# A change to a kernel

A Trainium2 kernel in Tile. Each change is traced through the code before it is run; then its result is given, and at the end why.

## The inputs

From the reference program:

~~~python
D_MODEL = 2048
BATCH = 1
SEQ = 512
DEPTH = 1
HEAD_DIM = 64
N_FOX_HEADS = 16
N_DIL_HEADS = 16
FOX_WIDTH = N_FOX_HEADS * HEAD_DIM
DIL_WIDTH = N_DIL_HEADS * HEAD_DIM
MIX_WIDTH = FOX_WIDTH + DIL_WIDTH
ROPE_THETA = 500000.0
ROPE_DIM = HEAD_DIM // 4
DILATED_PAIRS = ((128, 1), (512, 4), (2048, 16))
Q_BLOCK = 128
PEER_HEADS = 8
PEER_N_KEYS = 128
PEER_N_EXPERTS = PEER_N_KEYS * PEER_N_KEYS
PEER_KEY_DIM = 256
PEER_HALF = PEER_KEY_DIM // 2
PEER_TOPK = 16
PEER_TOKEN_BLOCK = 128
RMS_EPS = 1e-6
IN_COLS = 3 * FOX_WIDTH + N_FOX_HEADS + 3 * DIL_WIDTH
kernel_name = 'hybrid_fox_dilated_peer_block'
_drawn_inputs = setup_inputs
def setup_inputs(seed: int = 0) -> dict:
    key = jax.random.key(seed)
    ks = jax.random.split(key, 16)
    f32 = jnp.float32
    x = jax.random.normal(ks[0], (BATCH, SEQ, D_MODEL), f32)
    attn_norm_gain = 1.0 + 0.02 * jax.random.normal(ks[1], (DEPTH, D_MODEL), f32)
    w_in = jax.random.normal(ks[2], (DEPTH, D_MODEL, IN_COLS), f32) * D_MODEL ** -0.5
    forget_bias = jax.random.uniform(ks[3], (DEPTH, N_FOX_HEADS), f32, 1.0, 6.0)
    fox_out_gain = 1.0 + 0.02 * jax.random.normal(ks[4], (DEPTH, FOX_WIDTH), f32)
    dil_out_gain = 1.0 + 0.02 * jax.random.normal(ks[5], (DEPTH, DIL_WIDTH), f32)
    w_out = jax.random.normal(ks[6], (DEPTH, MIX_WIDTH, D_MODEL), f32) * MIX_WIDTH ** -0.5
    ffn_norm_gain = 1.0 + 0.02 * jax.random.normal(ks[7], (DEPTH, D_MODEL), f32)
    peer_query = jax.random.normal(ks[8], (DEPTH, D_MODEL, PEER_HEADS * PEER_KEY_DIM), f32) * D_MODEL ** -0.5
    peer_sub_keys = jax.random.normal(ks[9], (DEPTH, PEER_HEADS, 2, PEER_N_KEYS, PEER_HALF), f32) * PEER_HALF ** -0.5
    peer_down = jax.random.normal(ks[10], (DEPTH, PEER_N_EXPERTS, D_MODEL), f32) * D_MODEL ** -0.5
    peer_up = jax.random.normal(ks[11], (DEPTH, PEER_N_EXPERTS, D_MODEL), f32) * (PEER_HEADS * PEER_TOPK) ** -0.5
    final_norm_gain = 1.0 + 0.02 * jax.random.normal(ks[12], (D_MODEL,), f32)
    return {'x': x, 'attn_norm_gain': attn_norm_gain, 'w_in': w_in, 'forget_bias': forget_bias,
            'fox_out_gain': fox_out_gain, 'dil_out_gain': dil_out_gain, 'w_out': w_out,
            'ffn_norm_gain': ffn_norm_gain, 'peer_query': peer_query, 'peer_sub_keys': peer_sub_keys,
            'peer_down': peer_down, 'peer_up': peer_up, 'final_norm_gain': final_norm_gain}
def setup_inputs(seed=0):
    import zlib
    import numpy as np
    out = dict(_drawn_inputs(seed))
    spreads = {}
    factors = {'fox_out_gain': 17.021,
     'dil_out_gain': 16.622,
     'ffn_norm_gain': 32.107,
     'final_norm_gain': 8.471}
    for name, (base, spread) in spreads.items():
        noise = np.random.default_rng([zlib.crc32(name.encode()), seed]).standard_normal(out[name].shape)
        drawn = base * np.exp(spread * noise) if base else spread * noise
        out[name] = __import__('jax').numpy.asarray(drawn.astype(out[name].dtype))
    for name, factor in factors.items():
        out[name] = (out[name] * factor).astype(out[name].dtype)
    return out
~~~

## The kernel

This version passes the check below.

~~~python
from contextlib import ExitStack
import concourse.bass as bass
import concourse.tile as tile
from concourse import mybir
from concourse.masks import make_identity
from concourse._compat import with_exitstack
F32 = mybir.dt.float32
F32R = mybir.dt.float32r
I32 = mybir.dt.int32
U32 = mybir.dt.uint32
AF = mybir.ActivationFunctionType
ALU = mybir.AluOpType
AX = mybir.AxisListType
PSUM = bass.MemoryType.PSUM
DRAM = bass.MemoryType.DRAM
P = 128
S = 512
NB = S // P
D = 2048
NK = D // P
HD = 64
NH = 16
W = NH * HD
EPS = 1e-6
NEG = -3.0e38
PH = 8
TK = 16
HK = PH * TK
NE1 = 128
NEXP = NE1 * NE1
GC = 32
ND = 352
NDB = -(-ND // P)
NGC = ND // GC
NTC = S // GC
GB = NB - 1
NE = 32
EB = GB - 1
E0 = P - NE
ER = P // NE
EH = 128 // ER
HOLD = 10
SPILL = 18
PACE = mybir.DependencyInfo(mybir.DependencyClass.Sync, mybir.DependencyReason.SCHED_ONLY)
CAND = [(0, 1, 16), (1, 1, 8), (2, 1, 5), (3, 1, 4), (4, 1, 3), (5, 3, 2), (8, 8, 1)]
NCAND = sum(n * m for _, n, m in CAND)
@with_exitstack
def peer_block(ctx, tc, x, x_t, w_qk, w_v, w_fg, w_o, w_pq, sub_keys, down_t, down, up_t, up,
               gains, fox_bias, ffn_row, fin_row, cos_t, sin_t, dil_mask, fox_mask, out, dbg=None):
    nc = tc.nc
    dbg = dbg or {}
    V, A, PE, G, DMA = nc.vector, nc.scalar, nc.tensor, nc.gpsimd, nc.sync
    const = ctx.enter_context(tc.tile_pool(name="const", bufs=1))
    wts = ctx.enter_context(tc.tile_pool(name="wts", bufs=1))
    dram = ctx.enter_context(tc.tile_pool(name="scratch", bufs=1, space=DRAM))
    small = ctx.enter_context(tc.tile_pool(name="small", bufs=1))
    ident = const.tile([P, P], F32, name="ident")
    make_identity(nc, ident)
    gn = const.tile([P, 3 * NK], F32, name="gn")
    DMA.dma_start(gn, gains)
    mhalf = const.tile([P, NB], F32, name="mhalf")
    G.memset(mhalf, -0.5)
    ahead = []
    def fetch(src, pool):
        raw = pool.tile([P, 1024], F32, tag="raw", name="raw", bufs=3)
        DMA.dma_start(raw, src)
        return raw
    def load_split(src, lo_on=None, pool=None, bufs=2):
        pool = pool or wts
        raw = ahead.pop(0) if ahead else fetch(src, pool)
        if isinstance(raw, tuple):
            return raw
        hi = pool.tile([P, 1024], F32R, tag="hi", name="hi", bufs=bufs)
        lo = pool.tile([P, 1024], F32R, tag="lo", name="lo", bufs=bufs)
        A.activation(hi, raw, AF.Copy)
        (lo_on or V).tensor_tensor(lo, raw, hi.bitcast(F32), ALU.subtract)
        return hi, lo
    def mm3(ps, a, b, first, last):
        PE.matmul(ps, a[1], b[0], start=first, stop=False)
        PE.matmul(ps, a[0], b[1], start=False, stop=False)
        return PE.matmul(ps, a[0], b[0], start=False, stop=last)
    def rstd_of(ss, n, name, width=NB):
        m = small.tile([P, NB], F32, tag="ms", name=f"ms_{name}", bufs=2)
        V.tensor_scalar(m[:, :width], ss, 1.0 / n, EPS, ALU.mult, ALU.add)
        r = small.tile([P, NB], F32, tag="rstd", name=f"rstd_{name}", bufs=2)
        G.tensor_tensor(r[:, :width], m[:, :width], mhalf[:, :width], ALU.pow)
        return r
    def diag_of(r, t, name):
        d = small.tile([P, P], F32, tag="diag", name=f"diag_{name}{t}", bufs=4)
        V.tensor_scalar(d, ident, r[:, t:t + 1], None, ALU.mult)
        return d
    act = tc.tile_pool(name="act", bufs=1)
    act_p = act.__enter__()
    xn = [act_p.tile([P, NK, S], F32R, name=f"xn{i}") for i in range(2)]
    def split_gain(dst, k, ps, gain):
        A.activation(dst[0][:, k, :], ps, AF.Copy, scale=gain)
        V.scalar_tensor_tensor(dst[1][:, k, :], ps, gain, dst[0][:, k, :].bitcast(F32), ALU.mult, ALU.subtract)
    ps_cm = tc.tile_pool(name="ps_a", bufs=1, space=PSUM)
    psa = ps_cm.__enter__()
    def bank(tag, name):
        return psa.tile([P, S], F32, tag=tag, name=name, bufs={"mm": 4, "s": 3, "o": 1}[tag])
    wf = wts.tile([P, NK, NH], F32, tag="raw", name="wf", bufs=3)
    DMA.dma_start(wf, w_fg)
    def dil_bank(n, name):
        return bank("mm", name)
    def fox_bank(n, name):
        return bank(("s", "s", "s", "o")[n % 4], name)
    with tc.tile_pool(name="xin", bufs=1, side="right") as xp:
        ones = xp.tile([P, P], F32, name="ones")
        G.memset(ones, 1.0)
        rps = bank("s", "rps")
        for t in range(NB):
            xx = xp.tile([P, D], F32, tag="x", name=f"x{t}", bufs=4)
            DMA.dma_start(xx, x[t * P:(t + 1) * P])
            junk = xp.tile([P, D], F32, name="junk", bufs=1)
            ss = xp.tile([P, 1], F32, name=f"ss{t}")
            A.activation(junk, xx, AF.Square, accum_out=ss)
            dg = diag_of(rstd_of(ss, D, f"x{t}", 1), 0, f"x{t}")
            PE.matmul(rps[:, t * P:(t + 1) * P], ones, dg, start=True, stop=True)
        xt = []
        for q in range(4):
            xx = xp.tile([P, 4, S], F32, name=f"xt{q}")
            DMA.dma_start(xx, x_t[:, q * 4:(q + 1) * 4])
            xt.append(xx)
            if q < 2:
                ahead.append(fetch(w_v[0, q], wts))
        rb = xp.tile([P, S], F32, name="rb")
        A.copy(rb, rps)
        ahead.append(load_split(None))
        ahead.insert(0, ahead.pop())
        for k in range(NK):
            xx = xt[k // 4][:, k % 4]
            (G if k % 2 else V).tensor_tensor(xx, xx, rb, ALU.mult)
            A.activation(xn[0][:, k], xx, AF.Copy, scale=gn[:, k:k + 1])
            V.scalar_tensor_tensor(xn[1][:, k], xx, gn[:, k:k + 1], xn[0][:, k].bitcast(F32), ALU.mult, ALU.subtract)
    mix_cm = tc.tile_pool(name="mixed", bufs=1, side="right")
    mix_p = mix_cm.__enter__()
    mixed = mix_p.tile([P, NB, D], F32, name="mixed")
    aug_d = dram.tile([NH, 6, 2, S], F32, name="aug_d")
    with tc.tile_pool(name="heads", bufs=1, side="right") as hp_:
        v_all = hp_.tile([P, NB, 2 * NH, HD + 2], F32, name="v_all")
        G.memset(v_all[:, :, :, HD:], 1.0)
        cosf = hp_.tile([P, S], F32, name="cosf")
        sinf = hp_.tile([P, S], F32, name="sinf")
        dmask = hp_.tile([P, 2, S], F32, tag="mask", name="dmask")
        for tl, src in ((cosf, cos_t), (sinf, sin_t), (dmask, dil_mask)):
            A.dma_start(tl, src)
        fb = hp_.tile([NH, 1], F32, name="fb")
        A.dma_start(fb, fox_bias)
        with tc.tile_pool(name="gate", bufs=1, side="right") as gp:
            wfh = gp.tile([P, NK, NH], F32R, name="wfh")
            wfl = gp.tile([P, NK, NH], F32R, name="wfl")
            A.activation(wfh, wf, AF.Copy)
            V.tensor_tensor(wfl, wf, wfh.bitcast(F32), ALU.subtract)
            fps = bank("s", "fps")
            for k in range(NK):
                mm3(fps[:NH], (wfh[:, k], wfl[:, k]), (xn[0][:, k], xn[1][:, k]), k == 0, k == NK - 1)
            def gt(name, dt=F32):
                return gp.tile([NH, S], dt, name=name)
            f, na, e, u, w1, w2, c = (gt(n) for n in ("f", "na", "e", "u", "w1", "w2", "c"))
            V.tensor_scalar(f, fps[:NH], fb, None, ALU.add)
            V.scalar_tensor_tensor(na, f, -1.0, f, ALU.mult, ALU.min)
            A.activation(e, na, AF.Exp)
            V.tensor_scalar(u, e, 1.0, None, ALU.add)
            A.activation(w1, u, AF.Ln)
            V.scalar_tensor_tensor(w2, u, -1.0, e, ALU.add, ALU.subtract)
            V.reciprocal(na, u)
            V.tensor_tensor(w2, w2, na, ALU.mult)
            V.tensor_tensor(w1, w1, w2, ALU.subtract)
            V.tensor_scalar(f, f, 0.0, None, ALU.min)
            V.tensor_tensor(f, f, w1, ALU.subtract)
            V.memset(u, 1.0)
            V.tensor_tensor_scan(c, u, f, 0.0, ALU.mult, ALU.add)
            ch, cl, nch, ncl, one = (gt(n, F32R) for n in ("ch", "cl", "nch", "ncl", "one"))
            A.activation(ch, c, AF.Copy)
            V.tensor_tensor(cl, c, ch.bitcast(F32), ALU.subtract)
            A.activation(nch, ch.bitcast(F32), AF.Copy, scale=-1.0)
            V.tensor_scalar(ncl, cl.bitcast(F32), -1.0, None, ALU.mult)
            A.activation(one, u, AF.Copy)
            for r, row in enumerate(((one, ch), (one, cl), (nch, one), (ncl, one), (one, one), (one, one))):
                for j, tl in enumerate(row):
                    A.dma_start(aug_d[:, r, j, :], tl.bitcast(F32))
            for g in range(4):
                pv = [bank("mm", f"pv{g}{t}") for t in range(NB)]
                for pc in range(8):
                    hi, lo = load_split(w_v[g, pc])
                    for t in range(NB):
                        for kk in range(2):
                            k = pc * 2 + kk
                            sl = slice(kk * S, (kk + 1) * S)
                            mm3(pv[t], tuple(z[:, k, t * P:(t + 1) * P] for z in xn),
                                (hi[:, sl], lo[:, sl]), k == 0, k == NK - 1)
                for t in range(NB):
                    (V.tensor_copy if t % 2 else A.copy)(v_all[:, t, g * 8:(g + 1) * 8, :HD], pv[t].rearrange("p (h d) -> p h d", h=8))
        with tc.tile_pool(name="att", bufs=1, side="right") as ap:
            rt = ap.tile([P, S], F32, name="rt")
            G.memset(rt, 0.0)
            def project(c):
                ps = bank("mm", f"mm{c}")
                for half in range(2):
                    hi, lo = load_split(w_qk[c, :, half * 1024:(half + 1) * 1024])
                    for kk in range(8):
                        k = half * 8 + kk
                        sl = slice(kk * P, (kk + 1) * P)
                        mm3(ps, (hi[:, sl], lo[:, sl]), (xn[0][:, k], xn[1][:, k]), k == 0, k == NK - 1)
                return ps
            def head(qk, r, mask, live, vh, ocol, nm):
                ka, qa, kx, qx = (qk[:, j] for j in range(4))
                st = ap.tile([P, 2 * NB], F32, tag="st", name=f"st_{nm}", bufs=4)
                for i in range(NB):
                    n = (i + 1) * P
                    sp = bank("s", f"s_{nm}{i}")
                    PE.matmul(sp[:, :n], qa[:r, i * P:n], ka[:r, :n], start=True, stop=True)
                    V.tensor_tensor_reduce(out=sp[:, :n], in0=sp[:, :n], in1=mask[:, 0, S - n:], scale=1.0, scalar=NEG,
                                           op0=ALU.add, op1=ALU.max, accum_out=st[:, i:i + 1])
                mt = bank("s", f"m_{nm}")
                PE.transpose(mt[:NB, :P], st[:, 0:NB], ident)
                mr = ap.tile([NB, 2, P], F32R, tag="mr", name=f"mr_{nm}", bufs=1)
                A.activation(mr[:, 0], mt[:NB, :P], AF.Copy, scale=-1.0)
                V.scalar_tensor_tensor(mr[:, 1], mt[:NB, :P], -1.0, mr[:, 0].bitcast(F32), ALU.mult, ALU.subtract)
                for j in range(2):
                    DMA.dma_start(qa[r + j:r + j + 1].rearrange("o (b t) -> o b t", b=NB).bitcast(F32),
                                  mr[:, j].bitcast(F32))
                pts = []
                for kb in range(NB):
                    n = S - kb * P
                    ks = slice(kb * P, (kb + 1) * P)
                    sp = bank("s", f"w_{nm}{kb}")
                    PE.matmul(sp[:, :n], kx[:, ks], qx[:, kb * P:], start=True, stop=False)
                    PE.matmul(sp[:, :n], ka[:r + 2, ks], qa[:r + 2, kb * P:], start=False, stop=True)
                    w = min(n, live)
                    V.tensor_tensor(sp[:, :w], sp[:, :w], mask[:, 1, :w], ALU.add)
                    pt = ap.tile([P, n], F32, tag=f"pt{kb}", name=f"pt_{nm}{kb}", bufs=2)
                    A.activation(pt, sp[:, :n], AF.Exp)
                    pts.append(pt)
                op = bank("o", f"o_{nm}")[:, :NB * (HD + 2)].rearrange("p (b d) -> p b d", b=NB)
                for i in range(NB):
                    for kb in range(i + 1):
                        PE.matmul(op[:, i], pts[kb][:, (i - kb) * P:(i - kb + 1) * P], v_all[:, kb, vh],
                                  start=kb == 0, stop=kb == i)
                rd = st[:, NB:].unsqueeze(2)
                V.reciprocal(rd, op[:, :, HD:HD + 1])
                V.tensor_tensor(mixed[:, :, ocol:ocol + HD], op[:, :, :HD], rd.broadcast_to([P, NB, HD]), ALU.mult)
            mss = small.tile([P, 2, NB, 2], F32, name="mss")
            def squares(half):
                for t in range(NB):
                    for q in range(2):
                        src = mixed[:, t, half * W + q * S:half * W + (q + 1) * S]
                        junk = ap.tile([P, S], F32, tag="pt0", name="sqj", bufs=2)
                        if t % 2:
                            V.scalar_tensor_tensor(junk, src, 1.0, src, ALU.mult, ALU.mult,
                                                   accum_out=mss[:, half, t, q:q + 1])
                        else:
                            A.activation(junk, src, AF.Square, accum_out=mss[:, half, t, q:q + 1])
            mix_r = {}
            def mix_rows(half):
                ss = small.tile([P, NB], F32, name=f"gss{half}")
                V.tensor_reduce(ss, mss[:, half], AX.X, ALU.add)
                mix_r[half] = small.tile([P, NB], F32, name=f"mixr{half}")
                V.tensor_copy(mix_r[half], rstd_of(ss, W, f"g{half}"))
            def mix_transpose(half):
                for k in range(half * 8, half * 8 + 8):
                    ps = (dil_bank if half else fox_bank)(k, f"mt{k}")
                    for t in range(NB):
                        PE.transpose(ps[:, t * P:(t + 1) * P], mixed[:, t, k * P:(k + 1) * P], ident)
                    split_gain(mx, k, ps, gn[:, NK + k:NK + k + 1])
            for c in range(8):
                qks = [ap.tile([P, 4, S], F32R, tag="qk", name=f"qkd{2 * c + z}", bufs=3) for z in range(2)]
                for j in range(2):
                    ps = project(2 * c + j)
                    xr = ap.tile([P, S], F32, tag="xr", name=f"xr{c}{j}", bufs=1)
                    A.activation(xr, ps, AF.Copy, scale=0.125 if j == 0 else 1.0)
                    for b0 in (0, HD):
                        DMA.dma_start(rt[b0:b0 + 8], xr[b0 + 8:b0 + 16])
                        DMA.dma_start(rt[b0 + 8:b0 + 16], xr[b0:b0 + 8])
                    V.tensor_tensor(rt, rt, sinf, ALU.mult)
                    V.tensor_tensor(xr, xr, cosf, ALU.mult)
                    V.tensor_tensor(xr, xr, rt, ALU.add)
                    for z in range(2):
                        qk, src = qks[z], xr[z * HD:(z + 1) * HD]
                        top, bot = qk[:HD, 3 - j], qk[HD:, 3 - j]
                        A.activation(qk[:HD, 1 - j], src, AF.Copy)
                        A.activation(bot if j == 0 else top, src, AF.Copy)
                        if j == 0:
                            hi = (qk[:HD, 1], bot)[z]
                        else:
                            hi = (qk[:HD, 0], bot)[z]
                            if z:
                                A.activation(bot, src, AF.Copy)
                        V.tensor_tensor(top if j == 0 else bot, src, hi.bitcast(F32), ALU.subtract)
                for z in range(2):
                    DMA.dma_start(qks[z][HD:HD + 2, 0].bitcast(F32), aug_d[0, 4:6, 0])
                    head(qks[z], HD, dmask, S, NH + 2 * c + z, W + (2 * c + z) * HD, f"d{2 * c + z}")
            def out_project(g, half):
                po = [(dil_bank if half else fox_bank)(t, f"po{g}{half}{t}") for t in range(NB)]
                for pc in range(half * 4, half * 4 + 4):
                    hi, lo = load_split(w_o[g, pc])
                    for t in range(NB):
                        for kk in range(2):
                            k = pc * 2 + kk
                            sl = slice(kk * S, (kk + 1) * S)
                            mm3(po[t], tuple(z[:, k, t * P:(t + 1) * P] for z in mx), (hi[:, sl], lo[:, sl]),
                                k % 8 == 0, k % 8 == 7)
                return po
            fmask = hp_.tile([P, 2, S], F32, tag="mask", name="fmask")
            DMA.dma_start(fmask, fox_mask)
            squares(1)
            mix_rows(1)
            for c in range(8):
                qks = [ap.tile([P, 4, S], F32R, tag="qk", name=f"qkf{2 * c + z}", bufs=3) for z in range(2)]
                for z in range(2):
                    DMA.dma_start(qks[z][HD:HD + 6, 0:2].bitcast(F32), aug_d[2 * c + z])
                for j in range(2):
                    ps = project(16 + 2 * c + j)
                    sc = 0.125 if j == 0 else 1.0
                    for z in range(2):
                        src = ps[z * HD:(z + 1) * HD]
                        qk = qks[z]
                        top, bot = qk[:HD, 3 - j], qk[HD:, 3 - j]
                        A.activation(qk[:HD, 1 - j], src, AF.Copy, scale=sc)
                        A.activation(bot if j == 0 else top, src, AF.Copy, scale=sc)
                        V.scalar_tensor_tensor(top if j == 0 else bot, src, sc, qk[:HD, 1 - j].bitcast(F32),
                                               ALU.mult, ALU.subtract)
                if c == 7:
                    act.__exit__(None, None, None)
                    act = tc.tile_pool(name="act2", bufs=1)
                    mx_p = act.__enter__()
                    mx = [mx_p.tile([P, NK, S], F32R, name=f"mx{i}") for i in range(2)]
                for z in range(2):
                    head(qks[z], HD + 4, fmask, P, 2 * c + z, (2 * c + z) * HD, f"f{2 * c + z}")
            if "mixed" in dbg:
                DMA.dma_start(dbg["mixed"].rearrange("(t p) d -> p t d", p=P), mixed)
            mix_transpose(1)
            mix_transpose(0)
            po_dil = out_project(0, 1)
            squares(0)
            mix_rows(0)
    mix_cm.__exit__(None, None, None)
    h_d = dram.tile([S, D], F32, name="h_d")
    hn_d = dram.tile([NE + P, D], F32, name="hn_d")
    hpool_cm = tc.tile_pool(name="hpool", bufs=1, side="right")
    hpool = hpool_cm.__enter__()
    h = hpool.tile([P, NB, D], F32, name="h")
    hss = hpool.tile([P, NB, 4], F32, name="hss")
    with tc.tile_pool(name="res", bufs=1, side="right") as rp:
        for g in range(4):
            gs = slice(g * S, (g + 1) * S)
            xr = []
            for t in range(NB):
                xx = rp.tile([P, S], F32, tag="xres", name=f"xres{g}{t}", bufs=5)
                DMA.dma_start(xx, x[t * P:(t + 1) * P, gs])
                xr.append(xx)
            if g:
                po_dil = out_project(g, 1)
            po = out_project(g, 0)
            for t in range(NB):
                V.scalar_tensor_tensor(h[:, t, gs], po_dil[t], mix_r[1][:, t:t + 1], xr[t], ALU.mult, ALU.add)
            for t in range(NB):
                V.scalar_tensor_tensor(h[:, t, gs], po[t], mix_r[0][:, t:t + 1], h[:, t, gs], ALU.mult, ALU.add)
                junk = rp.tile([P, S], F32, tag="hjunk", name="hjunk", bufs=2)
                A.activation(junk, h[:, t, gs], AF.Square, accum_out=hss[:, t, g:g + 1])
                DMA.dma_start(h_d[t * P:(t + 1) * P, gs], h[:, t, gs])
    act.__exit__(None, None, None)
    ps_cm.__exit__(None, None, None)
    act = tc.tile_pool(name="act3", bufs=1)
    act_p = act.__enter__()
    ctx.callback(lambda: act.__exit__(None, None, None))
    hn = [act_p.tile([P, NTC, NK, GC], F32R, name=f"hn{i}") for i in range(2)]
    hsum = small.tile([P, NB], F32, name="hsum")
    hdiag, rlast = [], {}
    for t in range(NB):
        V.tensor_reduce(hsum[:, t:t + 1], hss[:, t], AX.X, ALU.add)
        r = rstd_of(hsum[:, t:t + 1], D, f"h{t}", 1)
        hdiag.append(diag_of(r, 0, f"h{t}"))
        if t >= EB:
            rlast[t] = small.tile([P, 1], F32, name=f"rlast{t}")
            V.tensor_copy(rlast[t], r[:, 0:1])
    psum = ctx.enter_context(tc.tile_pool(name="psum", bufs=1, space=PSUM))
    def aux(name):
        return psum.tile([P, S], F32, tag="aux", name=name, bufs=4)
    for k in range(NK):
        ps = aux(f"ht{k}")
        for t in range(NB):
            PE.matmul(ps[:, t * P:(t + 1) * P], h[:, t, k * P:(k + 1) * P], hdiag[t], start=True, stop=True)
        psr = ps.rearrange("p (c t) -> p c t", c=NTC)
        gain = gn[:, 2 * NK + k:2 * NK + k + 1]
        A.activation(hn[0][:, :, k], psr, AF.Copy, scale=gain)
        V.scalar_tensor_tensor(hn[1][:, :, k], psr, gain, hn[0][:, :, k].bitcast(F32), ALU.mult, ALU.subtract)
    with tc.tile_pool(name="rows", bufs=1, side="right") as rp:
        for q in range(2):
            cs = slice(q * 1024, (q + 1) * 1024)
            fr = rp.tile([P, 1024], F32, name="fr", bufs=2)
            DMA.dma_start(fr, ffn_row[:, cs].broadcast_to([P, 1024]))
            fe = rp.tile([P, 1024], F32, name="fe", bufs=2)
            V.scalar_tensor_tensor(fe[E0:], h[E0:, EB, cs], rlast[EB][E0:], fr[E0:], ALU.mult, ALU.mult)
            DMA.dma_start(hn_d[:NE, cs], fe[E0:])
            V.scalar_tensor_tensor(fr, h[:, GB, cs], rlast[GB], fr, ALU.mult, ALU.mult)
            DMA.dma_start(hn_d[NE:, cs], fr)
    if "h" in dbg:
        DMA.dma_start(dbg["h"].rearrange("(t p) d -> p t d", p=P), h)
    hpool_cm.__exit__(None, None, None)
    res = ctx.enter_context(tc.tile_pool(name="res2", bufs=1))
    top = res.tile([P, NB, PH, TK], F32, name="top")
    ex = res.tile([P, NB, PH, TK], F32, name="ex")
    gidx = res.tile([P, HK], I32, name="gidx")
    gidx_e = res.tile([P, EH], I32, name="gidx_e")
    gate_e = res.tile([P, EH], F32, name="gate_e")
    hid_d = dram.tile([SPILL, P, ND], F32, name="hid_d")
    hold_p = ctx.enter_context(tc.tile_pool(name="hold", bufs=HOLD))
    with tc.tile_pool(name="route", bufs=1, side="right") as rp:
        iota = rp.tile([P, NCAND], F32, name="iota_c")
        G.iota(iota, pattern=[[1, NCAND]], base=0, channel_multiplier=0, allow_small_or_imprecise_dtypes=True)
        sk = rp.tile([P, 2 * PH, NE1], F32, name="sk")
        DMA.dma_start(sk, sub_keys)
        def top16(vals, idx, src, width, nm):
            rest = rp.tile([P, width], F32, tag=f"rest{width}", name=f"rest_{nm}", bufs=3)
            V.max(vals[:, 0:8], src)
            V.match_replace(rest, vals[:, 0:8], src, NEG)
            V.max(vals[:, 8:16], rest)
            V.max_index(idx[:, 0:8], vals[:, 0:8], src)
            V.max_index(idx[:, 8:16], vals[:, 8:16], rest)
        def gate_exp(hh):
            t = top[:, :, hh]
            tmx = rp.tile([P, NB, 1], F32, name="tmx", bufs=2)
            V.tensor_copy(tmx, t[:, :, 0:1])
            V.tensor_tensor(t, t, tmx.broadcast_to([P, NB, TK]), ALU.subtract)
            A.activation(t, t, AF.Exp)
        for hh in range(PH):
            vals, idxf = [], []
            for half in range(2):
                hp = 2 * hh + half
                ps = aux(f"pq{hp}")
                for piece in range(2):
                    src = w_pq[hp, :, piece * 1024:(piece + 1) * 1024]
                    hi, lo = load_split(src, G, rp, 4) if hp else load_split(src)
                    for kk in range(8):
                        k = piece * 8 + kk
                        sl = slice(kk * P, (kk + 1) * P)
                        mm3(ps, (hi[:, sl], lo[:, sl]), (hn[0][:, :, k], hn[1][:, :, k]), k == 0, k == NK - 1)
                qt = rp.tile([P, S], F32, name="qt", bufs=2)
                A.copy(qt, ps)
                sc = aux(f"sc{hp}")
                for b in range(NB):
                    PE.matmul(sc[:, b * P:(b + 1) * P], qt[:, b * P:(b + 1) * P], sk[:, hp], start=True, stop=True)
                vv = rp.tile([P, NB, TK], F32, name="vv", bufs=4)
                ii = rp.tile([P, NB, TK], U32, name="ii", bufs=2)
                for b in range(NB):
                    top16(vv[:, b], ii[:, b], sc[:, b * P:(b + 1) * P], P, f"{hp}{b}")
                fi = rp.tile([P, NB, TK], F32, name="fi", bufs=4)
                V.tensor_scalar(fi, ii, 128.0 if half == 0 else 1.0, None, ALU.mult)
                vals.append(vv)
                idxf.append(fi)
            cand = rp.tile([P, NB, NCAND], F32, name="cand", bufs=2)
            cex = rp.tile([P, NB, NCAND], F32, name="cex", bufs=2)
            for dst, (a, b) in ((cand, vals), (cex, idxf)):
                o = 0
                for i, n, m in CAND:
                    dd = dst[:, :, o:o + n * m].rearrange("p b (n m) -> p b n m", n=n)
                    V.tensor_tensor(dd, a[:, :, i:i + n].unsqueeze(3).broadcast_to([P, NB, n, m]),
                                    b[:, :, 0:m].unsqueeze(2).broadcast_to([P, NB, n, m]), ALU.add)
                    o += n * m
            pos = rp.tile([P, NB, TK], U32, name="pos", bufs=2)
            for b in range(NB):
                top16(top[:, b, hh], pos[:, b], cand[:, b], NCAND, f"c{hh}{b}")
            posf = rp.tile([P, NB, TK], F32, name="posf", bufs=2)
            V.tensor_copy(posf, pos)
            for b in range(NB):
                oh = rp.tile([P, TK, NCAND], F32, name="oh", bufs=2)
                V.tensor_tensor(oh, iota.unsqueeze(1).broadcast_to([P, TK, NCAND]),
                                posf[:, b].unsqueeze(2).broadcast_to([P, TK, NCAND]), ALU.is_equal)
                (V if hh == PH - 1 or b % 2 else G).tensor_tensor(oh, oh, cex[:, b].unsqueeze(1).broadcast_to([P, TK, NCAND]), ALU.mult)
                V.tensor_reduce(ex[:, b, hh], oh, AX.X, ALU.add)
            if hh:
                gate_exp(hh - 1)
        gate_exp(PH - 1)
        den = rp.tile([P, NB, PH], F32, name="den")
        V.tensor_reduce(den, top, AX.X, ALU.add)
        V.reciprocal(den, den)
        V.tensor_tensor(top, top, den.unsqueeze(3).broadcast_to([P, NB, PH, TK]), ALU.mult)
        for dst, src in ((gidx_e, ex), (gate_e, top)):
            for r in range(ER):
                V.tensor_copy(dst[r * NE:(r + 1) * NE], src[E0:, EB].rearrange("p h k -> p (h k)")[:, r * EH:(r + 1) * EH])
        V.tensor_copy(gidx, ex[:, GB])
    if "ex" in dbg:
        DMA.dma_start(dbg["ex"], ex)
        DMA.dma_start(dbg["gate"], top)
    hold = [None] * NE1
    def down_tile(e, lo_on):
        ps = psum.tile([P, NGC, GC], F32, tag="dn", name=f"dn{e}", bufs=4)
        for piece in range(2):
            hi, lo = load_split(down_t[e, :, piece * 1024:(piece + 1) * 1024], lo_on[piece])
            for kk in range(8):
                k = piece * 8 + kk
                sl = slice(kk * P, (kk + 1) * P)
                mm3(ps, (hi[:, sl], lo[:, sl]), (hn[0][:, 0:NGC, k], hn[1][:, 0:NGC, k]), k == 0, k == NK - 1)
        hold[e] = hold_p.tile([P, ND], F32, tag="hold", name=f"hold{e}")
        A.activation(hold[e], ps.rearrange("p c t -> p (c t)"), AF.Gelu_apprx_tanh)
    g_d = dram.tile([NGC, P, NE1, GC], F32, name="g_d")
    with tc.tile_pool(name="gates", bufs=1, side="right") as gp:
        iota = gp.tile([P, P], F32, name="iota_e")
        G.iota(iota, pattern=[[1, P]], base=0, channel_multiplier=0, allow_small_or_imprecise_dtypes=True)
        exi = gp.tile([P, NDB, HK], I32, name="exi")
        tmp = gp.tile([P, NDB, HK], I32, name="exj")
        exv = ex.rearrange("p b h k -> p b (h k)")
        tpv = top.rearrange("p b h k -> p b (h k)")
        i1f = gp.tile([P, NDB, HK], F32, name="i1f")
        i2f = gp.tile([P, NDB, HK], F32, name="i2f")
        V.tensor_copy(exi, exv[:, 0:NDB])
        V.tensor_scalar(tmp, exi, 7, None, ALU.arith_shift_right)
        V.tensor_copy(i1f, tmp)
        V.tensor_scalar(tmp, exi, 127, None, ALU.bitwise_and)
        V.tensor_copy(i2f, tmp)
        i1t, i2t, gtt = (gp.tile([P, NDB, P], F32, name=n) for n in ("i1t", "i2t", "gtt"))
        for dst, src in ((i1t, i1f), (i2t, i2f), (gtt, tpv)):
            ps = aux("gt")
            for b in range(NDB):
                PE.transpose(ps[:, b * P:(b + 1) * P], src[:, b], ident)
            A.copy(dst, ps[:, :NDB * P].rearrange("p (b t) -> p b t", b=NDB))
        QT = 8
        iob = iota.unsqueeze(1).broadcast_to([P, QT, P])
        for ch in range(NGC):
            stg = gp.tile([P, NE1, GC], F32, name="stg", bufs=2)
            for q in range(GC // QT):
                t0 = ch * GC + q * QT
                b, o = divmod(t0, P)
                def col(t):
                    return t[:, b, o:o + QT].unsqueeze(2).broadcast_to([P, QT, P])
                o2 = gp.tile([P, QT, P], F32, name="o2", bufs=4)
                o1 = gp.tile([P, QT, P], F32, name="o1", bufs=4)
                V.tensor_tensor(o2, iob, col(i2t), ALU.is_equal)
                V.tensor_tensor(o1, iob, col(i1t), ALU.is_equal)
                if (ch * (GC // QT) + q) % 3:
                    G.tensor_tensor(o1, o1, col(gtt), ALU.mult)
                else:
                    for t in range(QT):
                        A.activation(o1[:, t], o1[:, t], AF.Copy, scale=gtt[:, b, o + t:o + t + 1])
                for qq in range(QT // 4):
                    ps = aux("gm")
                    for t in range(4):
                        PE.matmul(ps[:, t * P:(t + 1) * P], o2[:, qq * 4 + t], o1[:, qq * 4 + t], start=True, stop=True)
                    tt = q * QT + qq * 4
                    A.copy(stg[:, :, tt:tt + 4].rearrange("p i t -> p t i"), ps.rearrange("p (t i) -> p t i", t=4))
            DMA.dma_start(g_d[ch], stg)
    yp = ctx.enter_context(tc.tile_pool(name="yp", bufs=1, side="right"))
    yacc = yp.tile([P, NK, ND], F32, name="yacc")
    hng = {"e": yp.tile([P, D], F32, tag="hy", name="hng_e")}
    for r in range(ER):
        DMA.dma_start(hng["e"][r * NE:(r + 1) * NE], hn_d[:NE])
    with tc.tile_pool(name="exp", bufs=1, side="right") as xp:
        sel = xp.tile([P, NE], F32, name="sel")
        V.tensor_copy(sel, ident[:, 0:NE])
        for r in range(1, ER):
            V.tensor_tensor(sel, sel, ident[:, r * NE:(r + 1) * NE], ALU.add)
        steps = [(w, part, j) for part, n in (("e", EH), ("g", HK)) for w in (down, up) for j in range(n)]
        lists = {"e": (gidx_e, gate_e), "g": (gidx, top.rearrange("p b h k -> p b (h k)")[:, GB])}
        dots = {p: xp.tile([P, n], F32, name=f"dots_{p}") for p, n in (("e", EH), ("g", HK))}
        coef = {p: xp.tile([P, n], F32, name=f"coef_{p}") for p, n in (("e", EH), ("g", HK))}
        yg = {}
        gstep = [0]
        def gather_step(after):
            n = gstep[0]
            gstep[0] += 1
            if n >= len(steps):
                return
            table, part, j = steps[n]
            ix, gate = lists[part]
            last = j == ix.shape[1] - 1
            if part == "g" and n and steps[n - 1][1] == "e":
                hng["g"] = yp.tile([P, D], F32, tag="hy", name="hng_g")
                DMA.dma_start(hng["g"], hn_d[NE:])
            rows = xp.tile([P, D], F32, tag="rows", name=f"rows{n}", bufs=3)
            ld = G.indirect_dma_start(out=rows, out_offset=None, in_=table,
                                 in_offset=bass.IndirectOffsetOnAxis(ap=ix[:, j:j + 1], axis=0))
            tc.add_manual_dep(ld.ins, after.ins.name, PACE, reason="pace")
            if table is down:
                V.scalar_tensor_tensor(rows, rows, 1.0, hng[part], ALU.mult, ALU.mult, accum_out=dots[part][:, j:j + 1])
                if last:
                    A.activation(coef[part], dots[part], AF.Gelu_apprx_tanh)
                    V.tensor_tensor(coef[part], coef[part], gate, ALU.mult)
            elif j == 0:
                yg[part] = yp.tile([P, D], F32, tag="hy", name=f"yg_{part}")
                V.tensor_scalar(yg[part], rows, coef[part][:, j:j + 1], None, ALU.mult)
            else:
                V.scalar_tensor_tensor(yg[part], rows, coef[part][:, j:j + 1], yg[part], ALU.mult, ALU.add)
            if table is up and last:
                fin_part(part)
        fss = {b: xp.tile([P, 4], F32, name=f"fss{b}") for b in (*range(NDB), "e", "g")}
        fin = {}
        def fin_square(src, b, q):
            junk = xp.tile([P, S], F32, tag="gt", name="fjunk", bufs=1)
            n = src.shape[0]
            A.activation(junk[:n], src, AF.Square, accum_out=fss[b][:n, q:q + 1])
        def fin_load():
            for b in range(NDB):
                n = min(P, ND - b * P)
                for half in range(2):
                    tag = ("raw", "raw", "raw", "hi", "hi", "lo")[b * 2 + half]
                    t = wts.tile([P, 1024], F32, tag=tag, name=f"hf{b}{half}", bufs=3 if tag == "raw" else 2)
                    DMA.dma_start(t[:n], h_d[b * P:b * P + n, half * 1024:(half + 1) * 1024])
                    fin[b, half] = t
            fin["row"] = xp.tile([P, D], F32, tag="rows", name="frow", bufs=3)
            DMA.dma_start(fin["row"], fin_row.broadcast_to([P, D]))
        def fin_part(part):
            r0, n = (GB * P, P) if part == "g" else (ND, NE)
            t = xp.tile([P, D], F32, tag="rows", name=f"hf_{part}", bufs=3)
            DMA.dma_start(t[:n], h_d[r0:r0 + n])
            row = xp.tile([P, D], F32, tag="rows", name=f"frow_{part}", bufs=3)
            DMA.dma_start(row[:n], fin_row.broadcast_to([n, D]))
            for q in range(4):
                cs = slice(q * S, (q + 1) * S)
                y = yg[part][:, cs]
                if part == "e":
                    y = aux(f"ye{q}")[:n]
                    PE.matmul(y, sel, yg[part][:, cs], start=True, stop=True)
                V.tensor_tensor(t[:n, cs], t[:n, cs], y, ALU.add)
                fin_square(t[:n, cs], part, q)
                V.tensor_tensor(t[:n, cs], t[:n, cs], row[:n, cs], ALU.mult)
            for half in range(2):
                fin[part, half] = t[:, half * 1024:(half + 1) * 1024]
            fin_rows(part, r0, n)
        def fin_quarter(q):
            cs = slice((q % 2) * S, (q % 2 + 1) * S)
            for b in range(NDB):
                n = min(P, ND - b * P)
                ps = aux(f"yt{q}{b}")[:n]
                for c in range(4):
                    PE.transpose(ps[:, c * P:(c + 1) * P], yacc[:, q * 4 + c, b * P:b * P + n], ident)
                t = fin[b, q // 2][:n, cs]
                V.tensor_tensor(t, t, ps, ALU.add)
                fin_square(t, b, q)
                V.tensor_tensor(t, t, fin["row"][:n, q * S:(q + 1) * S], ALU.mult)
                if q == 3:
                    fin_rows(b, b * P, n)
        def fin_rows(b, r0, n):
            ssum = xp.tile([P, 1], F32, name="fsum", bufs=2)
            V.tensor_reduce(ssum[:n], fss[b][:n], AX.X, ALU.add)
            m = xp.tile([P, 1], F32, name="fm", bufs=2)
            V.tensor_scalar(m[:n], ssum[:n], 1.0 / D, EPS, ALU.mult, ALU.add)
            r = xp.tile([P, 1], F32, name="fr", bufs=2)
            G.tensor_tensor(r[:n], m[:n], mhalf[:n, 0:1], ALU.pow)
            for half in range(2):
                cs = slice(half * 1024, (half + 1) * 1024)
                t = fin[b, half][:n]
                if half:
                    V.tensor_scalar(t, t, r[:n, 0:1], None, ALU.mult)
                else:
                    A.activation(t, t, AF.Copy, scale=r[:n, 0:1])
                DMA.dma_start(out[r0:r0 + n, cs], t)
        for e in range(NE1 - SPILL, NE1):
            down_tile(e, (G, G))
            DMA.dma_start(hid_d[e - (NE1 - SPILL)], hold[e])
        for e in range(HOLD):
            down_tile(e, (G, G))
        NG = 4
        pslot = 0
        for g in range(NE1 // NG):
            gt = xp.tile([P, NGC, NG, GC], F32, name="gt", bufs=1)
            DMA.dma_start(gt, g_d[:, :, g * NG:(g + 1) * NG, :].rearrange("c p e t -> p c e t"))
            pp = []
            for j in range(NG):
                e = g * NG + j
                hv = hold[e].rearrange("p (c t) -> p c t", c=NGC)
                V.tensor_tensor(hv, hv, gt[:, :, j, :], ALU.mult)
                ph, pl = (z[:, NGC:].rearrange("p c k t -> p (c k t)")[:, pslot * ND:(pslot + 1) * ND] for z in hn)
                pslot = (pslot + 1) % 7
                A.activation(ph, hold[e], AF.Copy)
                V.tensor_tensor(pl, hold[e], ph.bitcast(F32), ALU.subtract)
                pp.append((ph, pl))
            for dc in range(8):
                raw = xp.tile([P, NG, 256], F32, tag="uraw", name="uraw", bufs=3)
                DMA.dma_start(raw, up_t[g, dc])
                uh = xp.tile([P, NG, 256], F32R, tag="uhi", name="uhi", bufs=2)
                ul = xp.tile([P, NG, 256], F32R, tag="ulo", name="ulo", bufs=2)
                A.activation(uh, raw, AF.Copy)
                V.tensor_tensor(ul, raw, uh.bitcast(F32), ALU.subtract)
                for half in range(2):
                    c = dc * 2 + half
                    ps = aux("up")
                    sl = slice(half * P, (half + 1) * P)
                    for j in range(NG):
                        mm = mm3(ps[:, :ND], (uh[:, j, sl], ul[:, j, sl]), pp[j], j == 0, j == NG - 1)
                    if g == 0:
                        V.tensor_copy(yacc[:, c], ps[:, :ND])
                    else:
                        V.tensor_tensor(yacc[:, c], yacc[:, c], ps[:, :ND], ALU.add)
                if dc % 2:
                    e = HOLD + g * NG + dc // 2
                    if e < NE1 - SPILL:
                        down_tile(e, (V, G))
                    elif e < NE1:
                        hold[e] = hold_p.tile([P, ND], F32, tag="hold", name=f"hold{e}")
                        DMA.dma_start(hold[e], hid_d[e - (NE1 - SPILL)])
                for _ in range(1 + (dc % 2 == 0) if HOLD + g * NG < NE1 - SPILL else 1):
                    gather_step(mm)
                if g == NE1 // NG - 2 and dc == 0:
                    fin_load()
                if g == NE1 // NG - 1 and dc % 2:
                    fin_quarter(dc // 2)
def _arrays(inputs):
    import numpy as np
    def a(name):
        return np.asarray(inputs[name])
    w_in = a("w_in")[0]
    fq, fk, fv, fg, dq, dk, dv = np.split(w_in, [W, 2 * W, 3 * W, 3 * W + NH, 4 * W + NH, 5 * W + NH], axis=1)
    def stationary(w):
        return w.reshape(NK, P, -1, P).transpose(2, 1, 0, 3).reshape(-1, P, D)
    def moving(w):
        return w.reshape(8, 2, P, -1, S).transpose(3, 0, 2, 1, 4).reshape(-1, 8, P, 1024)
    def pairs(q, k):
        return np.stack([stationary(q), stationary(k)], axis=1).reshape(-1, P, D)
    pos = np.arange(S, dtype=np.float32)
    inv = (np.float32(500000.0) ** (-np.arange(0, 16, 2, dtype=np.float32) / np.float32(16.0))).astype(np.float32)
    ang = (pos[None, :] * inv[:, None]).astype(np.float32)
    cos_t = np.ones((P, S), np.float32)
    sin_t = np.zeros((P, S), np.float32)
    for b0 in (0, HD):
        cos_t[b0:b0 + 8] = cos_t[b0 + 8:b0 + 16] = np.cos(ang)
        sin_t[b0:b0 + 8] = -np.sin(ang)
        sin_t[b0 + 8:b0 + 16] = np.sin(ang)
    qd = np.arange(P)[:, None] + (S - P) - np.arange(S)[None, :]
    d = np.stack([qd, np.arange(S)[None, :] - np.arange(P)[:, None]], axis=1)
    mult = (d <= 128) * 1.0 + (d % 4 == 0) + (d % 16 == 0)
    live = (d >= 0) & (mult > 0)
    dil_mask = np.where(live, np.log(np.maximum(mult, 1.0)), -1.0e30).astype(np.float32)
    fox_mask = np.where(d >= 0, 0.0, -1.0e30).astype(np.float32)
    gains = np.concatenate([a("attn_norm_gain")[0], a("fox_out_gain")[0], a("dil_out_gain")[0], a("ffn_norm_gain")[0]])
    return {
        "x": a("x")[0],
        "x_t": a("x")[0].reshape(S, NK, P).transpose(2, 1, 0),
        "w_qk": np.concatenate([pairs(dq, dk), pairs(fq, fk)]),
        "w_v": np.concatenate([moving(fv), moving(dv)]),
        "w_fg": fg.reshape(NK, P, NH).transpose(1, 0, 2),
        "w_o": moving(a("w_out")[0]),
        "w_pq": stationary(a("peer_query")[0]),
        "sub_keys": a("peer_sub_keys")[0].reshape(2 * PH, NE1, P).transpose(2, 0, 1),
        "down_t": a("peer_down")[0].reshape(NE1, NE1, NK, P).transpose(0, 3, 2, 1).reshape(NE1, P, D),
        "down": a("peer_down")[0],
        "up_t": a("peer_up")[0].reshape(NE1 // 4, 4, NE1, 8, 256).transpose(0, 3, 2, 1, 4),
        "up": a("peer_up")[0],
        "gains": gains.reshape(3 * NK, P).T,
        "fox_bias": a("forget_bias").reshape(NH, 1),
        "ffn_row": a("ffn_norm_gain").reshape(1, D),
        "fin_row": a("final_norm_gain").reshape(1, D),
        "cos_t": cos_t, "sin_t": sin_t, "dil_mask": dil_mask, "fox_mask": fox_mask,
    }
def kernel(**inputs):
    import numpy as np
    import concourse.bacc as bacc
    from concourse.bass_utils import run_bass_kernel_spmd
    arrays = {f"in_{k}": np.ascontiguousarray(v) for k, v in _arrays(inputs).items()}
    nc = bacc.Bacc("TRN2", target_bir_lowering=False, num_devices=1)
    args = {k[3:]: nc.dram_tensor(k, v.shape, mybir.dt.from_np(v.dtype), kind="ExternalInput").ap()
            for k, v in arrays.items()}
    out = nc.dram_tensor("out_0", (S, D), F32, kind="ExternalOutput").ap()
    with tile.TileContext(nc) as tc:
        peer_block(tc, out=out, **args)
    r = run_bass_kernel_spmd(nc, [arrays], core_ids=[0])
    return r.results[0]["out_0"].reshape(1, S, D)
~~~

## The check

Each version is built for the chip and then run in the instruction-level simulator with its race detector on. The run must end, and the outputs must be finite and agree with the reference within bounds. A version can fail by a data race, a semaphore race, a deadlock, NaN or inf, wrong values, a read of memory that it has not written, or a refusal by the build. The simulator fills memory that was never written with NaN and refuses most reads of bytes that still belong to an earlier tile. Tile gives a tile its slot at its first write; tiles of one tag take their slots in the order in which the code first writes them, while other ready work may be reordered; a deadlock over slots is found when the kernel is built.

## Change 1, to the kernel above

~~~diff
--- before.py
+++ after.py
@@ -29,18 +29,20 @@
 NE1 = 128
 NEXP = NE1 * NE1
 GC = 32
-ND = 352
+ND = 320
 NDB = -(-ND // P)
 NGC = ND // GC
 NTC = S // GC
 GB = NB - 1
-NE = 32
+NE = 64
 EB = GB - 1
 E0 = P - NE
 ER = P // NE
 EH = 128 // ER
 HOLD = 10
 SPILL = 18
+NG = 8
+PRE = 48
 PACE = mybir.DependencyInfo(mybir.DependencyClass.Sync, mybir.DependencyReason.SCHED_ONLY)
 CAND = [(0, 1, 16), (1, 1, 8), (2, 1, 5), (3, 1, 4), (4, 1, 3), (5, 3, 2), (8, 8, 1)]
 NCAND = sum(n * m for _, n, m in CAND)
@@ -571,7 +573,8 @@
             rows = xp.tile([P, D], F32, tag="rows", name=f"rows{n}", bufs=3)
             ld = G.indirect_dma_start(out=rows, out_offset=None, in_=table,
                                  in_offset=bass.IndirectOffsetOnAxis(ap=ix[:, j:j + 1], axis=0))
-            tc.add_manual_dep(ld.ins, after.ins.name, PACE, reason="pace")
+            if after is not None:
+                tc.add_manual_dep(ld.ins, after.ins.name, PACE, reason="pace")
             if table is down:
                 V.scalar_tensor_tensor(rows, rows, 1.0, hng[part], ALU.mult, ALU.mult, accum_out=dots[part][:, j:j + 1])
                 if last:
@@ -650,9 +653,11 @@
             down_tile(e, (G, G))
             DMA.dma_start(hid_d[e - (NE1 - SPILL)], hold[e])
         for e in range(HOLD):
-            down_tile(e, (G, G))
-        NG = 4
-        pslot = 0
+            down_tile(e, (V, G))
+            for _ in range(PRE // HOLD):
+                gather_step(None)
+        pslot, npslot = 0, (NTC - NGC) * NK * GC // ND
+        due = 0.0
         for g in range(NE1 // NG):
             gt = xp.tile([P, NGC, NG, GC], F32, name="gt", bufs=1)
             DMA.dma_start(gt, g_d[:, :, g * NG:(g + 1) * NG, :].rearrange("c p e t -> p c e t"))
@@ -662,40 +667,39 @@
                 hv = hold[e].rearrange("p (c t) -> p c t", c=NGC)
                 V.tensor_tensor(hv, hv, gt[:, :, j, :], ALU.mult)
                 ph, pl = (z[:, NGC:].rearrange("p c k t -> p (c k t)")[:, pslot * ND:(pslot + 1) * ND] for z in hn)
-                pslot = (pslot + 1) % 7
+                pslot = (pslot + 1) % npslot
                 A.activation(ph, hold[e], AF.Copy)
                 V.tensor_tensor(pl, hold[e], ph.bitcast(F32), ALU.subtract)
                 pp.append((ph, pl))
-            for dc in range(8):
-                raw = xp.tile([P, NG, 256], F32, tag="uraw", name="uraw", bufs=3)
-                DMA.dma_start(raw, up_t[g, dc])
-                uh = xp.tile([P, NG, 256], F32R, tag="uhi", name="uhi", bufs=2)
-                ul = xp.tile([P, NG, 256], F32R, tag="ulo", name="ulo", bufs=2)
+            for c in range(NK):
+                raw = xp.tile([P, NG, P], F32, tag="uraw", name="uraw", bufs=3)
+                DMA.dma_start(raw, up_t[g, c])
+                uh = xp.tile([P, NG, P], F32R, tag="uhi", name="uhi", bufs=2)
+                ul = xp.tile([P, NG, P], F32R, tag="ulo", name="ulo", bufs=2)
                 A.activation(uh, raw, AF.Copy)
                 V.tensor_tensor(ul, raw, uh.bitcast(F32), ALU.subtract)
-                for half in range(2):
-                    c = dc * 2 + half
-                    ps = aux("up")
-                    sl = slice(half * P, (half + 1) * P)
-                    for j in range(NG):
-                        mm = mm3(ps[:, :ND], (uh[:, j, sl], ul[:, j, sl]), pp[j], j == 0, j == NG - 1)
-                    if g == 0:
-                        V.tensor_copy(yacc[:, c], ps[:, :ND])
+                ps = aux("up")
+                for j in range(NG):
+                    mm = mm3(ps[:, :ND], (uh[:, j], ul[:, j]), pp[j], j == 0, j == NG - 1)
+                if g == 0:
+                    V.tensor_copy(yacc[:, c], ps[:, :ND])
+                else:
+                    V.tensor_tensor(yacc[:, c], yacc[:, c], ps[:, :ND], ALU.add)
+                e = HOLD + g * NG + c // 2
+                if c % 2 and e < NE1:
+                    if e < NE1 - SPILL:
+                        down_tile(e, (V, V))
                     else:
-                        V.tensor_tensor(yacc[:, c], yacc[:, c], ps[:, :ND], ALU.add)
-                if dc % 2:
-                    e = HOLD + g * NG + dc // 2
-                    if e < NE1 - SPILL:
-                        down_tile(e, (V, G))
-                    elif e < NE1:
                         hold[e] = hold_p.tile([P, ND], F32, tag="hold", name=f"hold{e}")
                         DMA.dma_start(hold[e], hid_d[e - (NE1 - SPILL)])
-                for _ in range(1 + (dc % 2 == 0) if HOLD + g * NG < NE1 - SPILL else 1):
+                due += 1.5 if e < NE1 - SPILL else 0.75
+                while due >= 1:
                     gather_step(mm)
-                if g == NE1 // NG - 2 and dc == 0:
+                    due -= 1
+                if g == NE1 // NG - 2 and c == 4:
                     fin_load()
-                if g == NE1 // NG - 1 and dc % 2:
-                    fin_quarter(dc // 2)
+                if g == NE1 // NG - 1 and c % 4 == 3:
+                    fin_quarter(c // 4)
 def _arrays(inputs):
     import numpy as np
     def a(name):
@@ -735,7 +739,7 @@
         "sub_keys": a("peer_sub_keys")[0].reshape(2 * PH, NE1, P).transpose(2, 0, 1),
         "down_t": a("peer_down")[0].reshape(NE1, NE1, NK, P).transpose(0, 3, 2, 1).reshape(NE1, P, D),
         "down": a("peer_down")[0],
-        "up_t": a("peer_up")[0].reshape(NE1 // 4, 4, NE1, 8, 256).transpose(0, 3, 2, 1, 4),
+        "up_t": a("peer_up")[0].reshape(NE1 // NG, NG, NE1, NK, P).transpose(0, 3, 2, 1, 4),
         "up": a("peer_up")[0],
         "gains": gains.reshape(3 * NK, P).T,
         "fox_bias": a("forget_bias").reshape(NH, 1),
~~~

### Trace

1. The hunks in order.
 - Constants: `ND` 352→320 and `NE` 32→64. Derived: NDB=3, NGC=10, E0=64, ER=2, EH=64. New: `NG = 8`, `PRE = 48`.
 - `gather_step`: the manual dependency is skipped when `after` is None.
 - Prologue: ten `down_tile` calls with `(V, G)`, each followed by `PRE // HOLD` calls of `gather_step(None)`. `npslot` is computed from the spare part of `hn`, and `due = 0.0` is added.
 - Up loop: 16 chunks of 128 columns with eight first keys per group. `uraw`, `uhi` and `ulo` are now [128, 8, 128], and the refill of `hold` happens at odd `c`.
 - Gather pacing is now by `due`, `fin_load` comes at c=4 and `fin_quarter` at c%4==3.
 - Host `up_t` is reshaped by `NG`.

2. Token cover. The dense part has tokens 0–319. The "e" part has `h[E0:, EB, cs]`, block 2 partitions 64–127, tokens 320–383. The "g" part has tokens 384–511. `hn_d` has `NE + P` = 192 rows: 64 from `fe[E0:]`, 128 from `fr`. For `gidx_e`, r=0,1 copies `src[64:]` columns r*64..r*64+63 into partitions r*64..r*64+63, which fills all 128 rows by 64. `hng["e"]` gets the 64 rows twice. `sel` is `ident[:, 0:64]` plus `ident[:, 64:128]`, so the matmul folds partitions p and p+64 into [64, 512] of one bank. The cover is complete; start partitions are 0 or 64.

3. Does `hn`'s spare part hold the new slots? `z[:, NGC:]` has 6·16·32 = 3072 elements per partition. `npslot` = 3072 // 320 = 9, using 2880. The old constant 7 agrees with 5·512 // 352 = 7. Group 0 takes slots 0–7; group 1 takes slot 8 and then 0–6. Those rewrites must follow group 0's matmuls, a WAR on tracked tiles in program order. One group holds eight pairs at most, so no slot is rewritten inside a group. Closed.

4. `hold` with ten slots. At g the loop reads hold 8g..8g+7 and at odd c writes e=10+8g+c//2, that is 10+8g..17+8g. Group 1 needs 8..15; 8 and 9 exist from the prologue, 10..17 come from group 0. The slot of hold[8g] is free once `ph` and `pl` are computed, both written before the chunk loop. At g=12, e is 106..113: four computed, four reloaded from `hid_d`. At g=14, e is 122..129, guarded by `e < NE1`. At g=15 hold 120..127 exist. No cycle is seen.

5. The up matmul. `reshape(16, 8, NE1, NK, P).transpose(0, 3, 2, 1, 4)` gives [g, c, second key, first key in the group, column], so `up_t[g, c]` is [128, 8, 128], equal to `raw`. `uh[:, j]` is [128, 128] against `pp[j]` [128, 320]; output is 1280 bytes, within one bank. Flags start at j==0 and stop at j==7. `gt` reads eight first keys per chunk from `g_d`, matching e=8g+j. Closed.

6. Space in the expert phase, bytes per partition: const 736, wts 28672, small about 2464, `hn` 65536, res2 5120, hold 12800, yp 20480+8192. The exp pool: sel 256, dots and coef 1536, rows 24576, fss 160, gt 10240, uraw 12288, uhi and ulo 16384, row scalars 192, giving 65632. The total is 209632. The Trainium skill's SBUF page puts the usable size at about 208 KiB = 212992. About 3.3 KB remain; it fits.

7. Early gathers. `gather_step(None)` reads `gidx_e` (filled in the route phase), `hng["e"]` (three-slot `rows`) and writes `dots`. The producers are all earlier in the code, and the removed edge was pacing only. The `rows` slots free after each V reduction. Closed.

8. Finish. `fin_load` at g=14, c=4 takes raw, hi and lo slots; the last `down_tile` is e=109 at g=12, c=7, so these are free. Block 2 has n=64, and `yacc[:, ..., 256:320]` transposes to 64 partitions. At c=3, 7, 11, 15 chunks q*4..q*4+3 of `yacc` are final. Closed for rows 0–319.

9. Are all gather steps issued? `steps` has 2·64 for "e" and 2·128 for "g": 384. `gather_step` is called in two places only.
 - Prologue: `PRE // HOLD` = 48 // 10 = 4, times ten tiles, = 40 (not 48).
 - g=0..11: e ranges up to 105, always below 110, so 16·1.5 = 24 each, 288 together.
 - g=12: e=106..109 for c=0..7 adds 12; c=8..15 at 0.75 adds 6; 18 together.
 - g=13, 14, 15: 16·0.75 = 12 each, 36 together.

 The in-loop sum is 342, and multiples of 0.75 are exact in binary, so 342 calls are made and `due` ends at 0. The total is 40+342 = 382.

10. Check against the passing code: its steps are 2·32+256 = 320; its loop gives 25 groups of 12 plus 7 of 8 = 356 calls, and the surplus ends at `if n >= len(steps): return`. The method of counting fits, and the change turns a surplus into a shortage of two.

11. What is lost: n=382 and 383 are the "g" up steps j=126 and j=127. `if table is up and last: fin_part(part)` fires for "g" only at j=127, so it never runs. The "e" part ends at n=127 and is written. `fin_part("g")` is the only writer of `out[384:512]`: `fin_quarter` covers rows 0–319 and "e" covers 320–383. So 128 output rows are never stored. Nothing waits on the missing instructions, since they are not generated; no hang follows. `yg["g"]` is simply left unread.

12. Weighing. No build refusal, race or slot cycle was found. The shortage is a Python count, certain on every schedule. The output rows 384–511 remain as the memory started, and the simulator fills memory never written with NaN, so the finite check on the output should fail. If the output buffer were prefilled with zeros, this would instead be wrong values; no kernel instruction reads the unwritten rows, so a refused read is less likely. The forecast is NaN in the output.

Verdict before the run: it produces NaN or inf (chance of passing: 3 in 100).

### Result

The version produced NaN or inf.

~~~text
output 0 (1, 512, 2048): relative error nan (under 2e-2 is asked for); farthest at (0, 384, 0): nan for -8.15207576751709; 262144 of 1048576 elements are not finite
~~~

## Trying a fix

Steps 9 and 11 found it: 262144 non-finite elements, from (0, 384, 0), are the 128 rows of 2048 that only `fin_part("g")` stores. The repair must supply at least two calls; `PRE` is where floor division lost eight.

~~~diff
--- before.py
+++ after.py
@@ -43,5 +43,5 @@
 SPILL = 18
 NG = 8
-PRE = 48
+PRE = 50
 PACE = mybir.DependencyInfo(mybir.DependencyClass.Sync, mybir.DependencyReason.SCHED_ONLY)
 CAND = [(0, 1, 16), (1, 1, 8), (2, 1, 5), (3, 1, 4), (4, 1, 3), (5, 3, 2), (8, 8, 1)]
~~~

`PRE // HOLD` becomes 5, so 50 + 342 = 392 calls cover 384 steps and eight return early. The last real step falls in g=15 at c=5, where `frow` holds one of three `rows` slots and `hf_g` and `frow_g` take the other two. No tile grows, and the 50 early steps stay within the 64 "e" down steps. The remaining risk is a wrong value or slot conflict in the previously ungenerated `fin_part("g")`. Chance of passing: 93 in 100.

The patched version passed the check.

The run confirms that the missing calls were the fault: rows 384–511 are now stored and agree with the reference, so the conflict feared in `fin_part("g")` did not appear. The patch cures the fault and keeps the whole change; ten more gathers go without a pacing edge. A larger pacing rate in `due`, or a loop after the groups that issues the remaining steps, would also serve. The patched version was not run on a chip.

## Why change 1 failed

The rule comes from the code: each call of `gather_step` issues one entry of `steps`, and nothing issues the rest after the last group, so the calls must number at least `len(steps)`. Before the change a surplus of calls, ended by `if n >= len(steps): return`, protected the final store. That the simulator fills never-written memory with NaN comes from the check. A chip would also never store those rows (not run).

The trace in hindsight. The forecast was right, and by the true cause. Steps 9 and 11 decided it. One detail is false: step 7 describes `hng["e"]` as three-slot `rows`, while the code makes it with `tag="hy"` in `yp`, a pool with `bufs=1`, and only the gathered tile is `rows`; the forecast does not rest on it. Recounted: the earlier kernel's steps and calls (step 10), nine `hn` slots (step 3) and 209632 bytes of SBUF (step 6) hold. The only guess was step 12's doubt about a zero prefill of the output; the message settles it. The patched version passed with the same tiles, so the space and slot-cycle doubts closed as the trace said.

To carry over. When work is issued by a paced counter, add up every call over all loop ranges, with integer division such as `PRE // HOLD` taken literally, and compare the sum with the length of the list, above all where the last entry triggers the output store.
